# A change to a kernel

A Trainium2 kernel in raw Bass. Each change is traced through the code before it is run; then its result is given, and at the end why.

## The inputs

From the reference program:

~~~python
D_MODEL = 1024
BATCH = 1
SEQ = 512
DEPTH = 2
DEC_BATCH = 1
DEC_SEQ = 64
PAST_LEN = 128
CHUNK = 64
ML_HEADS = 4
ML_DH = 128
ML_W = ML_HEADS * ML_DH
SG_GROUPS = 4
SG_CHUNK = 128
SG_W = 512
SG_GDIM = SG_W // SG_GROUPS
SW_HEADS = 8
SW_KV = 2
SW_REP = SW_HEADS // SW_KV
SW_DH = 64
SW_W = SW_HEADS * SW_DH
SW_KVW = SW_KV * SW_DH
WINDOW = 128
WIN_CHUNKS = WINDOW // CHUNK
BAND = (WIN_CHUNKS + 1) * CHUNK
ROPE_THETA = 10000.0
FFN_HIDDEN = 2816
N_BRANCH = 3
EPS = 1e-6
SPLIT_SIZES = (ML_W, ML_W, ML_W, ML_W, ML_HEADS, ML_HEADS, SG_W, SG_W, SW_W, SW_KVW, SW_KVW, N_BRANCH * D_MODEL)
D_IN = 4 * ML_W + 2 * ML_HEADS + 2 * SG_W + SW_W + 2 * SW_KVW + N_BRANCH * D_MODEL
kernel_name = 'hybrid_mlstm_gmlp_swa_stream_step'
~~~

The reference program's inputs, by name, type and shape:

~~~text
x_prompt: float32 [1, 512, 1024]
x_sample: float32 [1, 64, 1024]
c_prompt: float32 [1, 1024]
c_sample: float32 [1, 1024]
state_mlstm_C: float32 [2, 1, 4, 128, 128]
state_mlstm_n: float32 [2, 1, 4, 128]
state_mlstm_m: float32 [2, 1, 4]
cache_swa_k: float32 [2, 1, 128, 2, 64]
cache_swa_v: float32 [2, 1, 128, 2, 64]
w_ada: float32 [2, 1024, 6144]
b_ada: float32 [2, 6144]
g_pre_mix: float32 [2, 1024]
g_post_mix: float32 [2, 1024]
g_pre_ffn: float32 [2, 1024]
g_post_ffn: float32 [2, 1024]
w_in: float32 [2, 1024, 6920]
b_igate: float32 [2, 4]
b_fgate: float32 [2, 4]
ln_v_g: float32 [2, 512]
ln_v_b: float32 [2, 512]
w_spatial: float32 [2, 4, 128, 128]
b_spatial: float32 [2, 4, 128]
swa_sinks: float32 [2, 8]
w_br_mlstm: float32 [2, 512, 1024]
w_br_gmlp: float32 [2, 512, 1024]
w_br_swa: float32 [2, 512, 1024]
w_out: float32 [2, 1024, 1024]
w_ffn_in: float32 [2, 1024, 5632]
w_ffn_out: float32 [2, 2816, 1024]
~~~

## The kernel

This version passes the check below. Parts that the changes do not touch are left out, as marked.

~~~python
import numpy as np
import concourse.bass as bass
from concourse import mybir
from contextlib import ExitStack
DEPTH, D, SEQ, DSEQ, PAST = 2, 1024, 512, 64, 128
T = SEQ + DSEQ
HALF = T // 2
KT_ = D // 128
MLH, SGG, SWH, SWD = 4, 4, 8, 64
FFN = 2816
EPS = 1e-6
NTT = SEQ // 128
C_Q, C_K, C_V, C_MO, C_IF, C_SU, C_SV, C_WQ, C_WK, C_WV, C_GL = (
    0, 512, 1024, 1536, 2048, 2056, 2568, 3080, 3592, 3720, 3848)
BLOCKS = (6, 5, 5, 6)
NB, PLAINP = len(BLOCKS), 4
LASTB = NB - 1
SPAIRS = [b - PLAINP * (c == 0) for c, b in enumerate(BLOCKS)]
NSP = sum(SPAIRS)
WH = 512
PRODUCTS = ("p1", "p5", "p6", "p2", "p7", "p3", "p4")
SUMW = 100
SLOT = 8 * 136
NEG = -1.0e30
ML_SCALE, SW_SCALE = 128 ** -0.5, 64 ** -0.5
WOFF = {0: 0, 1: 512, 3: 896, 2: 1024, 4: 1280}
CO = {}
_at = 0
for _n, _w in (("ident", 128), ("mneg", 128), ("ones", 128), ("perm", 128), ("cos", T),
               ("sin", T), ("m1", 256), ("sel", 512)):
    CO[_n] = (_at, _at + _w)
    _at += _w
NCONST, NFIRST = _at, CO["perm"][0]
def constants():
    c = np.zeros((128, NCONST), np.float32)
    def put(n, a):
        c[:a.shape[0], CO[n][0]:CO[n][1]] = a
    p = np.arange(128)
    put("ident", np.eye(128, dtype=np.float32))
    swap = np.where(p % 64 < 32, p + 32, p - 32)
    perm = np.zeros((128, 128), np.float32)
    perm[swap, p] = 1.0
    put("perm", perm)
    put("mneg", np.where(p[:, None] <= p[None, :], 0.0, NEG).astype(np.float32))
    put("ones", np.ones((128, 128), np.float32))
    pos = np.concatenate([np.arange(SEQ), PAST + np.arange(DSEQ)]).astype(np.float32)
    inv = (np.float32(10000.0) ** (-np.arange(32, dtype=np.float32) / np.float32(32))).astype(np.float32)
    ang = (inv[p % 32][:, None] * pos[None, :]).astype(np.float32)
    put("cos", np.cos(ang))
    put("sin", np.sin(ang) * np.where(p % 64 < 32, -1.0, 1.0)[:, None].astype(np.float32))
    k = np.arange(256)
    late = p[:, None] >= 64
    put("m1", np.where((late & (k[None] < 64)) | (~late & (k[None] >= 192)), NEG, 0.0).astype(np.float32))
    sel = np.zeros((128, 4, 128), np.float32)
    for h in range(4):
        sel[h, h] = 1.0
    put("sel", sel.reshape(128, 512))
    return c
SWA = [(t, g) for t in range(NTT + 1) for g in range(2)]
HALVES = 12
ADA_IN = {(0, a): 0 for a in range(HALVES)}
ADA_IN.update({(1, a): 0 if a in (0, 1, 2, 3, 8) else 1 for a in range(HALVES)})
BACK_IN = {**ADA_IN, (1, 8): 1}
# ... lines 64 to 69 stand in the diff
             "fo0_1": (1, (2,), (0, 1)), "fo1_1": (1, (3,), (2,)), "fo2_1": (1, (), (3,))},
         1: {"qk4": (1, (4,), (8, 9)), "qk5": (1, (5,), (4,)), "wvif": (1, (6,), (5,)), "qk6": (1, (7,), (6,)),
             "wk": (1, (), (7,)), "fo0_4": (1, (), (10, 11))}}
NOTHING = (0, (), ())
def mod(lm, a):
    return f"mod{lm}_{a}"
def mback(lm, a):
    return f"mback{lm}_{a}"
def start_order(l):
    if l == 0:
        return ["par", "n1b", mod(0, 0), mback(0, 0)]
    return ["n1b", mod(*IN_P2[:1], IN_P2[1][1])]
def after(l, name):
    lm, mods, backs = AFTER[l].get(name, NOTHING)
    return [mod(lm, a) for a in mods] + [mback(lm, a) for a in backs]
def qk_order(l):
    out = [f"qk{i}" for i in range(STREAM[l])] + (["mdq"] if l == 0 else [])
    for i in range(STREAM[l], 8):
        if i == 6:
            out += ["wvif0", "wvif1", "wvif2"] + after(l, "wvif") + ["gt1", "gt2"]
        out += [f"qk{i}"] + after(l, f"qk{i}") + (["wst", "ckt"] if (l, i) == (0, 4) else [])
    return out + ["wk"] + after(l, "wk")
def with_squares(tile, p):
    out = []
    for i in range(8):
        out += [f"{tile}{i}"] + ([f"{p}q{i - 1}"] if 2 <= i < 7 else []) + ([f"{p}q6"] if i == 6 else [])
    return out
HPAIRS = [(nm, n) for nm in ("v", "mo", "wq", "su", "sv") for n in (0, 2)]
NHP = len(HPAIRS)
MIX = ["hc", "hr", "gt3", "kt0", "vt0", "vt1", "cm0", "kt1", "cm1", "vt2", "kt2", "cm2", "vt3", "kt3", "cm3"]
def _a(h):
    return [f"a1_{h}", f"a2_{h}", f"a3_{h}"]
def _b(h):
    return [f"b1_{h}"], [f"b2_{h}"]
def swa_slot(i):
    return (["pv%d" % (i - 2)] if 0 <= i - 2 < len(SWA) else []) + \
        (["tp%d" % (i - 1)] if 0 <= i - 1 < len(SWA) else []) + (["sc%d" % i] if i < len(SWA) else [])
for _h in range(4):
    MIX += _a(_h)[:1] + (_b(_h - 1)[1] if _h else []) + _a(_h)[1:] + _b(_h)[0]
MIX += _b(3)[1] + ["r4", "r0", "r1", "ko", "r2", "r3", "svt0", "svt1", "sc0"]
BRANCHES = (("ml", 0, 0), ("sw", 2, 1), ("sg", 1, 0))
PLAIN1 = 3
GPAIRS = [(1, n) for n in range(2 * PLAIN1, 8, 2)] + [(2, n) for n in range(0, 8, 2)]
NGP = len(GPAIRS)
Z_AFTER, Z_LATE = {0: (0, 1)}, {0: (2, 3)}
_s = 1
for _b_, (_nm, _g, _set) in enumerate(BRANCHES):
    for _n in range(0, 8, 2):
        if (_b_, _n) in GPAIRS:
            _p = GPAIRS.index((_b_, _n))
            MIX += [f"ga{_p}", f"gb{_p}"]
            if (_b_, _n) == (2, 6):
                MIX += [f"br2_{_i}" for _i in range(4, 8)]
            elif (_b_, _n) != (2, 4):
                MIX += [f"br{_b_}_{_n}", f"br{_b_}_{_n + 1}"]
            continue
        for _e in (f"g{_b_}_{_n}", f"g{_b_}_{_n + 1}"):
            MIX.append(_e)
            if (_b_, _n, _e[-1]) == (0, 0, "0"):
                MIX += ["svt2", "svt3"]
            if _b_ == 0:
                MIX += swa_slot(_s)
                _s += 1
        if _b_ == 1:
            MIX += [f"z{_i}" for _i in Z_AFTER.get(_n, ())]
        MIX += [f"br{_b_}_{_n}", f"br{_b_}_{_n + 1}"]
        if _b_ == 1:
            MIX += [f"z{_i}" for _i in Z_LATE.get(_n, ())]
        if _b_ == 0:
            MIX += swa_slot(_s)
            _s += 1
MIX += with_squares("wo", "p1")
MERGED = (0, 4, 1, 5, 2, 6, 3, 7)
def ffn_order(l):
    lm, (a, b) = IN_P1[l]
    out = ["p1s", mod(lm, a), "p1t", "p1b", "n2b", mod(lm, b)]
    out += [f"fi0_{i}" for i in range(2 * PLAINP)]
    for c in range(NB):
        out += [f"fs{c}_{u}" for u in range(4)]
        for i in range(8):
            out += [f"fo{c}_{i}"] + after(l, f"fo{c}_{i}")
            if l == 0:
                out += {(2, 2): ["par+", "wst+"], (LASTB, 0): ["ckt+"]}.get((c, i), [])
# ... lines 153 to 155 left out
    return out + (["p2s", mod(IN_P2[0], IN_P2[1][0]), "p2t", "p2b"] if l == 0 else ["p2s", "gk7"])
# ... lines 157 to 159 left out
G = {n: i for i, n in enumerate(ORDER)}
assert len(G) == len(ORDER)
UNITS = 4
def unit_turns():
    unit, turn, turns = {}, {}, [0] * UNITS
    first = G[1, f"fo{NB - 1}_0"]
    ring, at, others = list(range(UNITS)), 0, 0
    for i, (l, n) in enumerate(ORDER):
# ... lines 168 to 207 left out
CHUNK_OF.update({f"fo{_c}_{i}": P_FO + 8 * _c + i for _c in range(NB) for i in range(8)})
_plain = [n for n in ORDER if n[1] not in CHUNK_OF and n[1][:3] not in ("p1q", "p2q", "wvi", "fs0", "fs1", "fs2", "fs3") and n[1][:2] not in ("ga", "gb", "hc", "hr")]
PLAIN = {n: i for i, n in enumerate(_plain)}
RAW_LOADS = [NCH // 2 + 1, NCH // 2]
K_OF = {P_FO + 8 * c + i: nb for c, nb in enumerate(BLOCKS) for i in range(8)}
# ... lines 213 to 222 left out
def slots():
    last, out, prior = {0: -2, 1: -1, 5: None}, {}, {}
    for l in range(DEPTH):
        for p in range(P_FO):
# ... lines 227 to 234 left out
            s = FIXED.get(p, min((0, 1) + extras(l, p), key=lambda x: (last[x], x)))
# ... lines 236 to 247 left out
def build(nc, A, O, XD):
# ... lines 249 to 252 left out
    with ctx:
# ... lines 254 to 299 left out
        r = overlay("yg_region", 16 * T,
# ... lines 301 to 308 left out
                    [(f"{o}_{x}", [128, WH], f32r) for o in ("s4", "a22") for x in ("hi", "lo")],
# ... lines 310 to 317 left out
        OPND.update({o: (r[f"{o}_hi"], r[f"{o}_lo"]) for o in ("s4", "a22")})
# ... lines 319 to 338 left out
        VT, MO, WQ, KALL, ADA = r["v_tok"], r["mo_su"], r["wq"], r["kall"], r["ada"]
# ... lines 340 to 365 left out
        GOPND["a22"] = GA22H, r["g_a22_lo"]
# ... lines 367 to 372 left out
        MODS = sb("mod", [128, DEPTH, 6, 8, 2])
# ... lines 374 to 396 left out
        ADA_BUF = [ADA[:, 0, :], ADA[:, 1, :], ADA2[:, :], ADA3[:, :],
# ... lines 398 to 431 left out
        WEIGHTS = {"p1": "a11", "p5": "s1", "p6": "s2", "p2": "a12", "p7": "s3", "p3": "s4", "p4": "a22"}
# ... lines 433 to 437 left out
        RAWB = {"a11": RAW[0][:, 0:WH], "a12": RAW[0][:, WH:2 * WH], "a21": RAW[1][:, 0:WH], "a22": RAW[1][:, WH:2 * WH]}
# ... lines 439 to 443 left out
        H_OPERANDS = ("a11", "s1", "s2", "a12", "s3", "s4", "a22")
# ... lines 445 to 461 left out
        def q1(l, c, r):
            return unit(l, f"fs{c}_1")[:, 512 * (r % 2):512 * (r % 2) + HALF]
# ... lines 464 to 475 left out
        ada_loaded = [sem(f"ada_loaded{s}") for s in range(5)]
# ... lines 477 to 490 left out
        def nth(s, l, k=0):
            per, credit = rate[id(s)]
            return l * per + (k + (1 + credit))
        def before(s, l, k):
            return l * rate[id(s)][0] + (k + 1)
        proj_free = event("proj_free", 1, 1)
        x_ready = event("x_ready", 16)
        go_ready = event("go_ready", 16)
        osq_ready = event("osq_ready", 16)
        gsq_ready = event("gsq_ready", 16)
        acc1_added = event("acc1_added", 12)
        root1_ready = event("root1_ready", 2)
        u_ready = event("u_ready", 2)
        r1_used = event("r1_used", 2)
        root2_ready = event("root2_ready", 2)
        rstd2_ready = event("rstd2_ready", 2)
        merged2 = event("merged2", 8, 2)
        var_ready = event("var_ready", 1)
        dev_ready = event("dev_ready", 1)
        hs_ready = event("hs_ready", 16)
        hh_ready = event("hh_ready", 24)
        hl_ready = event("hl_ready", 24)
        if_ready = event("if_ready", 1)
        pair_tokens = event("pair_tokens", 2)
        nabs_ready = event("nabs_ready", 1)
        sp_ready = event("sp_ready", 1)
        m_ready = event("m_ready", 1)
        rows_ready = event("rows_ready", 1)
        d_ready = event("d_ready", 4)
        w_ready = event("w_ready", 4)
        yh_ready = event("yh_ready", 8)
        yl_ready = event("yl_ready", 8)
        rope_ready = event("rope_ready", 5)
        ln_ready = event("ln_ready", 5)
        hf_ready = event("hf_ready", 8)
        prod_ready, o_preset = event("prod_ready", 6), event("o_preset", 8)
        t_sum, t_hi, t_lo, t_lo_pool = (event(n, k) for n, k in (("t_sum", 4), ("t_hi", 4), ("t_lo", 3), ("t_lo_pool", 1)))
        s_raw = {b: sem(f"s_raw_{b}") for b in ("a11", "a12", "a21", "a22")}
        s_ahi, s_alo, s_sum, s_hi, s_lo, s_prod, s_e, s_c22, s_silu, s_u, s_y = (sem(n) for n in (
            "s_ahi", "s_alo", "s_sum", "s_hi", "s_lo", "s_prod", "s_e", "s_c22", "s_silu", "s_u", "s_y"))
        g_raw = {b: sem(f"g_raw_{b}") for b in ("a11", "a12", "a21", "a22")}
        g_ahi, g_alo, g_sum, g_hi, g_lo, g_prod, g_kept, g_c22, g_tanh = (sem(n) for n in (
            "g_ahi", "g_alo", "g_sum", "g_hi", "g_lo", "g_prod", "g_kept", "g_c22", "g_tanh"))
        gt_sum, gt_hi, gt_lo = (event(n, k) for n, k in (("gt_sum", 8), ("gt_hi", 4), ("gt_lo", 4)))
        h_raw = {b: sem(f"h_raw_{b}") for b in ("a11", "a12", "a21", "a22")}
        h_ahi, h_alo, h_sum, h_shi, h_slo, h_prod, h_kept, h_c22, h_first, h_last = (sem(n) for n in (
            "h_ahi", "h_alo", "h_sum", "h_shi", "h_slo", "h_prod", "h_kept", "h_c22", "h_first", "h_last"))
        ht_sum, ht_hi, ht_lo = (event(n, k) for n, k in (("ht_sum", 8), ("ht_hi", 4), ("ht_lo", 4)))
        x_spilled, x_back = sem("x_spilled"), sem("x_back")
        NS = len(SWA)
        mx_ready = event("mx_ready", NS)
        ex_ready = event("ex_ready", NS)
        pn_ready = event("pn_ready", NS)
        oh_ready = event("oh_ready", NS)
        gh_ready = event("gh_ready", 22)
        gl_ready = event("gl_ready", 22, 2)
        zb_ready = event("zb_ready", 4)
        c_stored, o_stored, ln_loaded, n_rows = sem("c_stored"), sem("o_stored"), sem("ln_loaded"), sem("n_rows")
        def done_by(name):
            return chunk_used if name in CHUNK_OF else group_done
        def done(l, name, i=0):
            if name in CHUNK_OF:
                return l * NCH + (i + (CHUNK_OF[name] + 3))
            return i + (PLAIN[l, name] + 1)
        def unit_of(l, name):
            return unit_free[UNIT[l, name]]
        def empty(l, name, i=0):
            return i + (TURN[l, name] + 1)
        def read(l, name, i=0):
            return i + (TURN[l, name] + 2)
        def apart(l, a, b):
            return UNIT[l, a] != UNIT[l, b]
        def ada_slot(lm, a):
            if lm and a in IN_P2[1]:
                return 2 + IN_P2[1].index(a)
            return int(a in (1, 4, 6, 11)) if lm else {0: 3, 1: 0, 2: 1, 3: 4}.get(a, a % 2)
        def staged(lm, a):
# ... lines 568 to 574 stand in the diff
        def gate_product(n, p):
            return 7 * n + PRODUCTS.index(p) + 1
        def h_product(n, p):
            return 7 * n + PRODUCTS.index(p) + 1
        def h_place_free(eng, l, q, o):
            i = 7 * q + H_OPERANDS.index(o)
            if i < 4:
                eng.wait_ge(chunk_used, last_in(l, (1 - i // 2,)))
            else:
                eng.wait_ge(h_prod, l * (7 * NHP) + (i - 3))
        def h_first_done(eng, l, q):
            if q == NHP - 1:
                eng.wait_ge(unit_of(l, "hr"), read(l, "hr"))
            else:
                eng.wait_ge(h_first, l * (NHP - 1) + (q + 1))
        def h_second_done(eng, l, q):
            if q == NHP - 1:
                eng.wait_ge(unit_of(l, "hc"), read(l, "hc"))
            else:
                eng.wait_ge(h_last, l * (NHP - 1) + (q + 1))
        def h_tile_done(eng, l, nm, i):
            (h_second_done if i % 2 else h_first_done)(eng, l, HPAIRS.index((nm, i - i % 2)))
        def spairs(l, c):
            return l * NSP + sum(SPAIRS[:c])
        def fo_used(l, c, i):
            return l * NCH + (P_FO + 8 * c + i + 3)
        def plain_used(l, slots):
            return l * NCH + max(p for p in range(P_FFN, P_FO) if SLOT_OF[l, p] in slots) + 3
        FO_AFTER = {0: "p6", 1: "p2", 2: "p3", 3: "p4"}
        def vrows(l):
            return l * (16 * VROW_DMAS) + 16 * VROW_DMAS
        def params(l):
            return l * (16 * PARAM_DMAS) + 16 * PARAM_DMAS
        def split_count(l, pos):
            return l * NCH + (pos + 3)
        def load_vectors(eng, lp):
            def row(name):
                return A[name][ds(lp, 1)]
            eng.dma_start(VROWS[0:48, :], row("b_ada").rearrange("l (k p) -> (l k) p", p=128)).then_inc(vrow_loaded, 16)
            for i, nm in enumerate(("g_pre_mix", "g_post_mix", "g_pre_ffn", "g_post_ffn")):
                eng.dma_start(VROWS[48 + 8 * i:56 + 8 * i, :],
                              row(nm).rearrange("l (k p) -> (l k) p", p=128)).then_inc(vrow_loaded, 16)
# ... lines 617 to 622 stand in the diff
            def __call__(self):
                self.n += 1
                return 1
            def all(self):
                return self.n
        block = ctx.enter_context(nc.Block())
        @block.sync
        def _(sp):
            sp.dma_start(CST[:, 0:NFIRST], A["consts"][:, 0:NFIRST]).then_inc(consts_loaded, 16)
            def input_tile(t):
                if t < NTT:
                    sp.dma_start(XIO[:, t, :], A["x_prompt"][0, t * 128:(t + 1) * 128, :]).then_inc(x_loaded[t], 16)
                else:
                    sp.dma_start(XIO[64:128, NTT, :], A["x_sample"][0, :, :]).then_inc(x_loaded[NTT], 16)
            for t in (0, NTT, 1, 2, 3):
                input_tile(t)
            part_load(sp, 0, 0)
            for l in range(DEPTH):
                def ada_after(lm, a, older):
                    nm = mod(lm, older)
                    sp.wait_ge(done_by(nm), done(ADA_IN[lm, older], nm))
                    part_load(sp, lm, a)
                def load(s, pos, dst, src):
                    sp.wait_ge(chunk_split, l * NCH + (pos + 1))
                    sp.dma_start(dst, src).then_inc(raw_loaded[s], 16)
                w_in = A["w_in"][ds(l, 1)].rearrange("l (k p) c -> p (l k) c", p=128)
                def cols(s, pos, src, c):
                    load(s, pos, RAW[s][:, 0:1024].rearrange("p (k c) -> p k c", k=8), src[:, :, ds(c, 128)])
                def par(dst, src, **how):
                    sp.dma_start(dst, src, **how).then_inc(param_loaded, 16)
                def load_params(lp):
                    def row(name):
                        return A[name][ds(lp, 1)]
                    par(WSP, row("w_spatial").rearrange("l g p r -> p (l g) r"))
                    par(CKR, row("cache_swa_k").rearrange("l b k g d -> (l b k) (g d)"))
                    par(CV[:, :], row("cache_swa_v").rearrange("l b k g d -> (l b k) (g d)"))
                    par(BSP[:, :], row("b_spatial").rearrange("l g p -> l (g p)").to_broadcast([128, 512]))
                    par(BIF[:, 0:4], row("b_igate").to_broadcast([128, 4]))
                    par(BIF[:, 4:8], row("b_fgate").to_broadcast([128, 4]))
                    par(SINK[:, :], row("swa_sinks").to_broadcast([128, 8]))
                    par(C0N[:, :, 0:128], row("state_mlstm_C").rearrange("l b h d e -> d (l b h) e"))
                    par(C0N[:, :, 128:129], row("state_mlstm_n").rearrange("l b h (d o) -> d (l b h) o", o=1),
                        allow_slow_non_contiguous=True)
                    par(M0[:, :], row("state_mlstm_m").rearrange("l b (h o) -> (l b h) o", o=1))
                def gate_blocks_read(o, n):
                    if o != "a21":
                        sp.wait_ge(g_alo, 3 * n + {"a11": 1, "a12": 2, "a22": 3}[o])
                    sp.wait_ge(g_sum, 4 * n + (4 if o == "a12" else 3))
                def gate_block(o, p, g, n, pos):
                    t, k0 = int(o[1] == "2"), 4 * (o[2] == "2")
                    if (BRANCHES[2][1], n) == (g, 6):
                        gate_blocks_read(o, l * NGP + p - 1)
                    else:
                        if p:
                            gate_blocks_read(o, l * NGP + p - 1)
                        sp.wait_ge(chunk_split, split_count(l, pos - 1 if (pos - 1) % 2 == t else pos - 2))
                    sp.dma_start(RAWB[o].rearrange("p (k c) -> p k c", k=4),
                                 w_in[:, k0:k0 + 4, ds(C_GL + g * D + (n + t) * 128, 128)]).then_inc(g_raw[o], 16)
                def gate_branch(pos, p, w_br, n):
                    for o in ("a21", "a22") if pos % 2 else ("a11", "a12"):
                        gate_blocks_read(o, l * NGP + p)
                    load(pos % 2, pos, RAW[pos % 2][:, 0:1024].rearrange("p (k c) -> p k c", k=4),
                         w_br[:, :, ds(n * 128, 256)])
                if l == 0:
                    cols(0, 0, w_in, 0)
                    cols(1, 1, w_in, 128)
                    part_load(sp, 0, 1)
                    cols(0, 2, w_in, 2 * 128)
                    part_load(sp, 0, 2)
                    part_load(sp, 0, 3)
                    cols(1, 3, w_in, 3 * 128)
                    sp.dma_start(CST[:, NFIRST:], A["consts"][:, NFIRST:]).then_inc(tables_loaded, 16)
                    load_params(0)
                    cols(0, 4, w_in, 4 * 128)
                    for i in range(2):
                        sp.wait_ge(part_done, i + 1)
                        part_load(sp, 0, 4 + i)
                else:
# ... lines 701 to 703 left out
                    for nm in (("cos", "sin"), ("sel", "sel")):
                        x = slice(CO[nm[0]][0], CO[nm[1]][1])
                        sp.dma_start(CST[:, x], A["consts"][:, x]).then_inc(tables_loaded, 16)
# ... lines 707 to 712 left out
                def h_blocks_read(o, n):
                    if o != "a21":
                        sp.wait_ge(h_alo, 3 * n + {"a11": 1, "a12": 2, "a22": 3}[o])
                    sp.wait_ge(h_sum, 4 * n + {"a11": 3, "a21": 3, "a12": 4, "a22": 1}[o])
# ... lines 717 to 726 left out
                load(0, P_WVIF, r0[:, :, 0:128], w_in[:, :, C_WV:C_WV + 128])
                sp.dma_start(r0[:, :, 128:136], w_in[:, :, C_IF:C_IF + 8]).then_inc(raw_loaded[0], 16)
                spill_x()
                if l == 1:
                    sp.wait_ge(chunk_used, done(1, "qk1"))
                    part_load(sp, 1, 5)
                for i, nm in enumerate(("qk6", "qk7", "wk")):
                    if l == 1 and i < 2:
                        ada_after(1, 6 + i, 4 + i)
                    if l == 0:
                        ada_after(0, 6 + i, 4 + i)
                        if i == 2:
                            ada_after(0, 9, 7)
                    pos = CHUNK_OF[nm]
                    cols(pos % 2, pos, w_in, C_WK if nm == "wk" else int(nm[-1]) * 128)
                if l == 0:
                    ada_after(0, 10, 8)
                    ada_after(0, 11, 9)
                for q, (nm, n) in enumerate(HPAIRS):
                    c = {"v": C_V, "mo": C_MO, "wq": C_WQ, "su": C_SU, "sv": C_SV}[nm] + n * 128
                    for o in ("a11", "a21", "a12", "a22"):
                        h_block(o, q, c)
                for b, (nm, g, _) in enumerate(BRANCHES):
                    w_br = A[{"ml": "w_br_mlstm", "sg": "w_br_gmlp", "sw": "w_br_swa"}[nm]][ds(l, 1)] \
                        .rearrange("l (k p) c -> p (l k) c", p=128)
                    for n in range(0, 8, 2):
                        pos = PAIR_AT[b, n]
                        if (b, n) in GPAIRS:
                            p = GPAIRS.index((b, n))
                            for o in (("a11", "a12", "a21", "a22") if pos % 2 == 0 else ("a21", "a22", "a11", "a12")):
                                gate_block(o, p, g, n, pos)
                            if (b, n) == (2, 4):
                                continue
                            if (b, n) == (2, 6):
                                gate_branch(pos - 1, p, w_br, 4)
                            gate_branch(pos, p, w_br, n)
                            continue
                        for e in range(2):
                            if (b, n) == (0, 0):
                                for o in ("a21", "a22") if e else ("a11", "a12"):
                                    h_blocks_read(o, l * NHP + NHP - 1)
                            cols((pos + e) % 2, pos + e, w_in, C_GL + g * D + (n + e) * 128)
                        if (b, n) == (0, 4):
                            sp.wait_ge(x_spilled, l * 16 + 16)
                            sp.wait_ge(chunk_used, done(l, "g0_0"))
                            sp.dma_start(X[:, :, :].rearrange("p k c -> p (k c)"), XD).then_inc(x_back, 16)
                        load(pos % 2, pos + 2, RAW[pos % 2][:, 0:1024].rearrange("p (k c) -> p k c", k=4),
                             w_br[:, :, ds(n * 128, 256)])
                w_out = A["w_out"][ds(l, 1)].rearrange("l (k p) c -> p (l k) c", p=128)
                for i in range(0, 4):
                    for s in range(2):
                        cols(s, i * 2 + (P_WO + s), w_out, i * 256 + s * 128)
                lm, (a, b) = IN_P1[l]
                sp.wait_ge(g_prod, 7 * NGP * (l + 1))
                part_load(sp, lm, a)
                sp.wait_ge(merged2, nth(merged2, l, 7))
                part_load(sp, lm, b)
                if l == 0:
                    load_vectors(sp, 1)
                    load_params(1)
                w_fi = A["w_ffn_in"][ds(l, 1)].rearrange("l (k p) c -> p (l k) c", p=128)
                w_fo = A["w_ffn_out"][ds(l, 1)].rearrange("l (k p) c -> p (l k) c", p=128)
                def block_load(b, n, j):
                    k0, c = 4 * (b[2] == "2"), (FFN if b[1] == "1" else 0) + j * 128
                    sp.dma_start(RAWB[b].rearrange("p (k c) -> p k c", k=4), w_fi[:, k0:k0 + 4, ds(c, 128)]).then_inc(s_raw[b], 16)
                def blocks_read(b, n):
                    if b == "a11":
                        sp.wait_ge(s_alo, 3 * n + 1)
                    elif b == "a12":
                        sp.wait_ge(s_alo, 3 * n + 2)
                    elif b == "a22":
                        sp.wait_ge(s_alo, 3 * n + 3)
                    sp.wait_ge(s_sum, 4 * n + (4 if b == "a12" else 3))
                for j in range(PLAINP):
                    for s in range(2):
                        cols(s, P_FFN + 2 * j + s, w_fi, j * 128 + s * FFN)
                j0 = 0
# ... lines 804 to 819 stand in the diff
                            for b in ("a11", "a12") if i == 0 else ("a21", "a22"):
                                blocks_read(b, n0 + SPAIRS[c] - 1)
                            sp.dma_start(RAW[p % 2][:, 0:nb * 128].rearrange("p (k c) -> p k c", k=nb),
                                         w_fo[:, j0:j0 + nb, ds(i * 128, 128)]).then_inc(raw_loaded[p % 2], 16)
                        else:
                            load(p % 2, p, RAW[p % 2][:, 0:nb * 128].rearrange("p (k c) -> p k c", k=nb),
                                 w_fo[:, j0:j0 + nb, ds(i * 128, 128)])
                        if (l, c) == (0, LASTB) and i in (3, 5):
                            sp.wait_ge(s_prod, 7 * NSP)
                            part_load(sp, 1, IN_P2[1][i == 5])
                    j0 += nb
            for t in range(NTT + 1):
                sp.wait_ge(x_out_added, t + 1)
                if t < NTT:
                    sp.dma_start(O["y_prompt"][0, t * 128:(t + 1) * 128, :], XTOK[:, t, :]).then_inc(out_done, 16)
                else:
                    sp.dma_start(O["y_sample"][0, :, :], XSTOK[64:128, :]).then_inc(out_done, 16)
            sp.wait_ge(out_done, 16 * (NTT + 1))
        @block.gpsimd
        def _(pool):
            pool.wait_ge(consts_loaded, 16)
            for l in range(DEPTH):
                def split(pos):
                    s = pos % 2
                    size = SLOT if pos == P_WVIF else 128 * K_OF.get(pos, 8)
                    loads = pos // 2 + 1 + (s == 0 and pos >= P_WVIF)
                    hi, lo = (x[:, 0, 0:size] for x in weights(l, pos, 1, size))
                    pool.wait_ge(raw_loaded[s], l * (16 * RAW_LOADS[s]) + 16 * loads)
                    if P_BR <= pos < P_BR + 3:
                        pool.wait_ge(h_prod, (l + 1) * (7 * NHP) - (4, 2, 0)[pos - P_BR])
                    elif PRIOR[l, pos] is not None:
                        pool.wait_ge(chunk_used, PRIOR[l, pos] + 3)
                    elif l == 0 and pos <= 4:
                        pool.wait_ge(x_in_t, NTT + 2)
                        pool.wait_ge(root2_ready, nth(root2_ready, 0))
                    else:
                        pool.wait_ge(group_done, done(0, mod(1, 3)))
                    pool.tensor_tensor(hi, RAW[s][:, 0:size],
                                       ONES[:, 0:1].to_broadcast([128, size]), ALU.mult).then_inc(chunk_hi, 1)
                    pool.wait_ge(chunk_hi, l * NCH + (pos + 1))
                    pool.tensor_tensor(lo, RAW[s][:, 0:size], hi.bitcast(f32),
                                       ALU.subtract).then_inc(chunk_split, 1)
                if l == 0:
                    pool.wait_ge(chunk_split, split_count(0, 3))
                    pool.wait_ge(hl_ready, nth(hl_ready, 0, 7))
                def gate_block_lo(o, p):
                    hi, lo = GOPND[o]
                    pool.wait_ge(g_ahi, 3 * (l * NGP + p) + {"a11": 1, "a12": 2, "a22": 3}[o])
                    pool.tensor_tensor(lo[:, :], RAWB[o], hi[:, :].bitcast(f32), ALU.subtract).then_inc(g_alo, 1)
                def h_block_lo(o, q):
                    hi, lo, _ = h_place(q, o)
                    pool.wait_ge(h_ahi, 3 * (l * NHP + q) + {"a11": 1, "a12": 2, "a22": 3}[o])
                    pool.tensor_tensor(lo, RAWB[o], hi.bitcast(f32), ALU.subtract).then_inc(h_alo, 1)
                for pos in range(4 * (l == 0), P_BR):
                    split(pos)
                for q in range(NHP):
                    for o in ("a11", "a12", "a22"):
                        h_block_lo(o, q)
                for pos in range(P_BR, PAIR_AT[GPAIRS[0]]):
                    if pos == P_BR + 2:
                        pool.wait_ge(pn_ready, nth(pn_ready, l, 0))
                    split(pos)
                for p, (b, n) in enumerate(GPAIRS):
                    for o in ("a11", "a12", "a22"):
                        gate_block_lo(o, p)
                    if (b, n) != (2, 4):
                        for pos in range(PAIR_AT[b, n] - ((b, n) == (2, 6)), PAIR_AT[b, n] + 1):
                            split(pos)
                for pos in range(P_WO, P_FO):
                    split(pos)
                def block_lo(o, n):
                    hi, lo = OPND[o]
                    pool.wait_ge(s_ahi, 3 * n + {"a11": 1, "a12": 2, "a22": 3}[o])
                    pool.tensor_tensor(lo[:, :], RAWB[o], hi[:, :].bitcast(f32), ALU.subtract).then_inc(s_alo, 1)
                def out_split(c, i):
                    pos, size = P_FO + 8 * c + i, 128 * BLOCKS[c]
                    s = pos % 2
# ... lines 897 to 906 left out
                for c in range(NB):
# ... lines 908 to 914 left out
                    for n in range(n0, n0 + SPAIRS[c]):
                        block_lo("a22", n)
# ... lines 917 to 922 left out
        def _(pe):
# ... lines 924 to 937 left out
            for l in range(DEPTH):
# ... lines 939 to 959 left out
                def out_group(c, i, nb, mh, ml, moving=None, between=None, ks=None):
                    name, pos = f"fo{c}_{i}", P_FO + 8 * c + i
                    o, wh, wl = halves(l, name), FOH[i % 4], FOL[i % 4]
                    for k in range(nb) if ks is None else ks:
# ... lines 964 to 967 left out
                        for a, mv, begins in ((wh, mh, True), (wh, ml, False), (wl, mh, False)):
                            if k == nb - 1 and a is wl and (ks is None or i == 1):
                                if i < 7 and follower(name)[1] == f"fo{c}_{i + 1}":
# ... lines 971 to 988 left out
                def group_begins(c, i):
# ... lines 990 to 992 left out
                    else:
                        pe.wait_ge(unit_of(l, f"fo{c}_{i}"), empty(l, f"fo{c}_{i}"))
                def product_begins(c, r, p):
                    n = spairs(l, c) + r
                    if p == "p1":
                        pe.wait_ge(s_alo, 3 * n + 1)
                        if r == 0:
                            pe.wait_ge(unit_of(l, f"fs{c}_1"), empty(l, f"fs{c}_1"))
# ... lines 1001 to 1050 left out
                def stream(names, pos, ready, between=None, order=range(8)):
                    for x, k in enumerate(order):
                        pe.wait_ge(hh_ready, nth(hh_ready, l, ready + x))
                        for e, nm in enumerate(names):
# ... lines 1055 to 1062 left out
                        for e, nm in enumerate(names):
# ... lines 1064 to 1109 left out
                def gathered(p):
                    tile = f"fo{LASTB}_6" if p == "p2" else "wo6"
# ... lines 1112 to 1133 left out
                def sums(p, fill=None):
                    j, tile = 8 * (p == "p2"), f"fo{LASTB}_7" if p == "p2" else "wo7"
# ... lines 1136 to 1157 left out
                def out_tokens(k):
                    pe.wait_ge(unit_of(l, f"fo{LASTB}_{k}"), read(l, f"fo{LASTB}_{k}"))
                    token_tiles(f"gk{k}", OMID[:, k, :])
                def modulate(lm, a, ks=range(8)):
                    nm, s = mod(lm, a), ada_slot(lm, a)
                    if ks[0] == 0:
                        pe.wait_ge(ada_loaded[s], ada_loads(lm, a))
                        pe.wait_ge(unit_of(l, nm), empty(l, nm))
                    wv = ADA_BUF[s].rearrange("p (k c) -> p k c", k=8)
# ... lines 1167 to 1172 left out
                def modulation_back(lm, a):
                    nm, source = mback(lm, a), mod(lm, a)
                    home = ADA_IN[lm, a]
# ... lines 1176 to 1178 left out
                def quarter(q):
                    o, s = unit(0, "mdq"), ada_slot(0, q)
                    pe.wait_ge(ada_loaded[s], ada_loads(0, q))
# ... lines 1182 to 1186 left out
                    wv = ADA_BUF[s].rearrange("p (k c) -> p k c", k=8)
# ... lines 1188 to 1255 left out
                def parts_after(name):
                    lm, mods, backs = AFTER[l].get(name, NOTHING)
# ... lines 1258 to 1261 left out
                if l == 0:
# ... lines 1263 to 1267 left out
                    pe.wait_ge(unit_of(0, mod(0, 0)), empty(0, mod(0, 0)))
# ... lines 1269 to 1347 left out
                def h_products(q, *xs):
                    for i, x in enumerate(xs):
# ... lines 1350 to 1533 left out
                def sw_transposes(i):
# ... lines 1535 to 1540 left out
                    for a, (c0, c1) in enumerate(((0, 128), (128, 256))[:1 if t == 0 else 2]
# ... lines 1542 to 1545 left out
                def sw_output(i):
# ... lines 1547 to 1560 left out
                    for odd in range(2):
                        o = unit(l, nm)[64 * odd:64 * odd + 64, 0:2 * n].rearrange("p (r c) -> p r c", r=2)
                        for x, (st, a, kk) in enumerate(parts):
# ... lines 1564 to 1641 left out
                def gate_pair(p):
                    gate_begins(p, "p1")
                    for i, x in enumerate(PRODUCTS):
# ... lines 1645 to 1655 left out
                for n in range(0, 8, 2):
# ... lines 1657 to 1663 left out
                    for g in Z_AFTER.get(n, ()):
# ... lines 1665 to 1669 left out
                    for g in Z_LATE.get(n, ()):
# ... lines 1671 to 1698 left out
                for c, nb in enumerate(BLOCKS):
# ... lines 1700 to 1702 left out
                    for i in range(8):
                        x = gathered("p2")
                        nm = f"fo{c}_{i}"
# ... lines 1706 to 1736 left out
        def _(act):
            step = Steps()
            act.dma_start(TS[0:8, 0, 0:128], A["c_prompt"].rearrange("b (k p) -> (b k) p", p=128)).then_inc(c_loaded, 16)
            act.dma_start(TS[8:16, 0, 0:128], A["c_sample"].rearrange("b (k p) -> (b k) p", p=128)).then_inc(c_loaded, 16)
# ... lines 1741 to 1755 left out
            for l in range(DEPTH):
                MOD = MODS[:, l]
                def row(name):
                    return A[name][ds(l, 1)]
# ... lines 1760 to 1777 left out
                def preset(k):
                    nm, older = f"fo{LASTB}_{k}", f"fo{LASTB - 1}_{k}"
# ... lines 1780 to 1782 left out
                def post_tile(p, k):
                    j, nm = 8 * (p == "p2") + k, f"wo{k}" if p == "p1" else f"fo{LASTB}_{k}"
# ... lines 1785 to 1825 left out
                def modulation_tile(lm, a):
                    nm = mod(lm, a)
                    home = ADA_IN[lm, a]
                    act.wait_ge(done_by(nm), done(home, nm))
                    if a >= 2 and (lm, a) != (0, 2):
                        x = STAGED_BEFORE.get((lm, a), a - 2)
# ... lines 1832 to 1835 left out
                def modulation_tiles(name):
                    lm, mods, _ = AFTER[l].get(name, NOTHING)
# ... lines 1838 to 1918 left out
                def after_p6(q):
                    h_keep(2, q)
                    h_block_high("a22", q)
# ... lines 1922 to 1955 left out
                for j, (a, b) in enumerate(((0, SEQ), (SEQ, T))):
# ... lines 1957 to 1967 left out
                def store_states(h):
                    act.wait_ge(unit_of(l, f"cm{h + 1}"), read(l, f"cm{h + 1}"))
                    for j, w in enumerate(("prompt", "sample")):
                        act.dma_start(O[f"C_{w}"][ds(l, 1), 0, h:h + 2].rearrange("l h d e -> (l d) h e"),
                                      COUT[:, h:h + 2, j, 0:128]).then_inc(c_stored, 16)
                def store_rows():
                    act.wait_ge(n_rows, l + 1)
                    for j, w in enumerate(("prompt", "sample")):
# ... lines 1976 to 2135 left out
                def gate_block_high(o, p):
                    n = l * NGP + p
                    act.wait_ge(g_raw[o], 16 * (n + 1))
                    if p:
                        act.wait_ge(g_prod, gate_product(n - 1, {"a11": "p1", "a12": "p2", "a22": "p4"}[o]))
# ... lines 2141 to 2189 left out
                for o, i in (("a11", 1), ("a12", 2), ("a22", 3)):
# ... lines 2191 to 2193 left out
                for p, bn in enumerate(GPAIRS):
# ... lines 2195 to 2214 left out
                    if p + 1 < NGP:
                        gate_block_high("a22", p + 1)
# ... lines 2217 to 2244 left out
                def block_high(o, c, r):
                    n = spairs(l, c) + r
                    act.wait_ge(s_raw[o], 16 * (n + 1))
                    if r or o == "a11":
                        if n:
                            act.wait_ge(s_prod, nth_product(n - 1, {"a11": "p1", "a12": "p2", "a22": "p4"}[o]))
# ... lines 2251 to 2307 left out
                for c in range(NB):
                    plain = PLAINP * (c == 0)
                    for r in range(SPAIRS[c]):
# ... lines 2311 to 2313 left out
                        block_high("a22", c, r)
# ... lines 2315 to 2339 left out
                    for i in range(8 if c < LASTB else 0):
                        nm = f"fo{c}_{i}"
# ... lines 2342 to 2374 left out
        def _(dve):
# ... lines 2376 to 2405 left out
            for i, ring in enumerate((gl_ready, merged2)):
                dve.memset(BN[:, i:i + 1], 0.0).then_inc(ring, 2)
            for l in range(DEPTH):
# ... lines 2409 to 2433 left out
                def parts_back(name):
                    lm, _, backs = AFTER[l].get(name, NOTHING)
# ... lines 2436 to 2496 left out
                def lo(w, k):
                    if (lh, w, k) == (1, 0, 0):
                        nm = mod(IN_P2[0], IN_P2[1][1])
# ... lines 2500 to 2506 left out
                def post_products(k):
                    nm, sq, j = f"fo{LASTB}_{k}", f"p2q{k}", 8 + k
# ... lines 2509 to 2528 left out
                def post_tile(p, k):
                    last = (l, p) == (DEPTH - 1, "p2")
                    j, nm = 8 * (p == "p2") + k, f"wo{k}" if p == "p1" else f"fo{LASTB}_{k}"
# ... lines 2532 to 2640 left out
                def h_weights(i, q):
                    n = l * NHP + q
                    if i == 1:
                        dve.wait_ge(h_raw["a21"], 16 * (n + 1))
                        dve.wait_ge(h_raw["a22"], 16 * (n + 1))
                        x = RAWB["a21"], RAWB["a22"], ALU.add
# ... lines 2647 to 2650 left out
                    elif i == 3:
                        x = RAWB["a11"], RAWB["a21"], ALU.subtract
# ... lines 2653 to 2757 left out
                for j, c in enumerate((SEQ - 1, T - 1)):
# ... lines 2759 to 3076 left out
                for n in range(0, 8, 2):
                    for e in range(2):
                        slot(x - 3, ln_work.get(x))
# ... lines 3080 to 3082 left out
                    slot(x - 3, ln_work.get(x))
# ... lines 3084 to 3095 left out
                def gate_weights(i, p):
# ... lines 3097 to 3099 left out
                    if i == 1:
                        dve.wait_ge(g_raw["a21"], 16 * (n + 1))
                        dve.wait_ge(g_raw["a22"], 16 * (n + 1))
                        x = RAWB["a21"], RAWB["a22"], ALU.add
# ... lines 3104 to 3107 left out
                    elif i == 3:
                        x = RAWB["a11"], RAWB["a21"], ALU.subtract
# ... lines 3110 to 3138 left out
                for n in range(0, 2 * PLAIN1, 2):
                    for g in Z_AFTER.get(n, ()):
# ... lines 3141 to 3165 left out
                    for g in Z_LATE.get(n, ()):
# ... lines 3167 to 3172 left out
                for p, (b, n) in enumerate(GPAIRS):
# ... lines 3174 to 3220 left out
                def t_add(i, dst, a, b):
                    if i == 0:
                        lm, fill = IN_P1[l]
                        nm = mod(lm, fill[1])
                        dve.wait_ge(done_by(nm), done(ADA_IN[lm, fill[1]], nm))
# ... lines 3226 to 3243 left out
                def weight_sum(i, c, r):
                    n = spairs(l, c) + r
                    if i == 1:
                        dve.wait_ge(s_raw["a21"], 16 * (n + 1))
                        dve.wait_ge(s_raw["a22"], 16 * (n + 1))
# ... lines 3249 to 3252 left out
                        x = sum_bank(l, c, 0), RAWB["a21"], RAWB["a22"], ALU.add
# ... lines 3254 to 3257 left out
                    elif i == 3:
# ... lines 3259 to 3264 left out
                        x = S3SUM[:, :], RAWB["a11"], RAWB["a21"], ALU.subtract
# ... lines 3266 to 3316 left out
                for c, nb in enumerate(BLOCKS):
# ... lines 3318 to 3353 left out
                    for i in range(8 if c < LASTB else 0):
                        nm = f"fo{c}_{i}"
                        if c:
                            dve.wait_ge(unit_of(l, f"fo{c - 1}_{i}"), read(l, f"fo{c - 1}_{i}"))
# ... lines 3358 to 3404 left out
_INS = ["x_prompt", "x_sample", "c_prompt", "c_sample", "state_mlstm_C", "state_mlstm_n", "state_mlstm_m",
        "cache_swa_k", "cache_swa_v", "w_ada", "b_ada", "g_pre_mix", "g_post_mix", "g_pre_ffn", "g_post_ffn",
# ... lines 3407 to 3414 left out
def ada_parts(w):
    parts = w.reshape(DEPTH, 8, 128, HALVES, 512).transpose(0, 3, 2, 1, 4).copy()
    shift_scale = w[0, :, 0:2048].reshape(8, 128, 2, 4, 256)
    parts[0, 0:4] = shift_scale.transpose(3, 1, 0, 2, 4).reshape(4, 128, 8, 512)
    return parts.reshape(DEPTH, HALVES, 128, 4096)
def kernel(**inputs):
# ... lines 3421 to 3426 left out
    for name in _INS:
        a = _np.ascontiguousarray(inputs[name])
        if name == "w_ada":
# ... lines 3430 to 3439 left out
~~~

## The check

Each version is built for the chip and then run in the instruction-level simulator with its race detector on. The run must end, and the outputs must be finite and agree with the reference within bounds. A version can fail by a data race, a semaphore race, a deadlock, NaN or inf, wrong values, a read of memory that it has not written, or a refusal by the build. The simulator fills memory that was never written with NaN and refuses most reads of bytes that still belong to an earlier tile. The race detector takes semaphore waits and drains, with what follows from them, as order. Queue order serves between TensorE's matmuls and transposes, except in the row-tile case below; on another engine it does not order a compute instruction's write after an earlier compute instruction's read, whatever the distance. It also counts as data races, when nothing orders them, two engines on one PSUM bank and 32-partition quadrant, reads included; two matmuls from different row tiles of one tiling mode into one bank and quadrant; and two Pool instructions in which different Q7 cores both read or both write the same 16 partitions, the cores being counted from each operand's start partition. A wait on an engine's compute instruction covers its earlier compute instructions. Most reads of SBUF or PSUM bytes last written under another tensor's name are refused, padding included.

## Change 1, to the kernel above

~~~diff
--- before.py
+++ after.py
@@ -64,6 +64,7 @@
 STAGED_BEFORE = {(1, 4): 8, (1, 5): 9, (1, 8): 2, (1, 9): 3}
 IN_P1 = {0: (1, (0, 1)), 1: (1, (10, 11))}
 IN_P2 = (1, (8, 9))
+IN_PIECES, PIECES = ((1, 2), (1, 3)), 8
 STREAM = {0: 3, 1: 4}
 AFTER = {0: {"qk3": (0, (4,), ()), "qk4": (0, (5,), (4,)), "qk5": (0, (6,), (5,)), "wvif": (0, (7,), (6,)),
              "qk6": (0, (8, 9), (7,)), "qk7": (0, (10,), (8, 9)), "wk": (0, (11,), (10, 11)),
@@ -568,7 +569,7 @@
             return a % 2
         def ada_loads(lm, a):
             s = ada_slot(lm, a)
-            return 16 * sum(1 for x in range(lm + 1) for y in range(HALVES)
+            return 16 * sum(PIECES if (x, y) in IN_PIECES else 1 for x in range(lm + 1) for y in range(HALVES)
                             if ada_slot(x, y) == s and (x, y) <= (lm, a))
         def nth_product(n, p):
             return 7 * n + PRODUCTS.index(p) + 1
@@ -617,6 +618,9 @@
         def part_load(eng, lm, a):
             s = ada_slot(lm, a)
             eng.dma_start(ADA_BUF[s], A["w_ada"][lm, a]).then_inc(ada_loaded[s], 16)
+        def part_piece(eng, lm, a, i):
+            s, w = ada_slot(lm, a), 4096 // PIECES
+            eng.dma_start(ADA_BUF[s][:, i * w:i * w + w], A["w_ada"][lm, a][:, i * w:i * w + w]).then_inc(ada_loaded[s], 16)
         class Steps:
             def __init__(self):
                 self.n = 0
@@ -804,16 +808,18 @@
                 for c, nb in enumerate(BLOCKS):
                     n0, plain = spairs(l, c), PLAINP * (c == 0)
                     for r in range(SPAIRS[c]):
-                        for b in ("a11", "a12", "a21", "a22") if r == 0 else ("a11", "a21", "a12", "a22"):
+                        for i, b in enumerate(("a11", "a12", "a21", "a22") if r == 0 else ("a11", "a21", "a12", "a22")):
                             if r == 0:
                                 pos = P_FO + 8 * c - (2 if b[1] == "1" else 1)
                                 sp.wait_ge(chunk_split, split_count(l, pos))
                             else:
                                 blocks_read(b, n0 + r - 1)
                             block_load(b, n0 + r, j0 + plain + r)
-                        if r == 1:
-                            for a in AFTER[l].get(f"fo{c}_1", NOTHING)[1]:
-                                ada_after(1, a, a - 1)
+                            if r in (1, 2):
+                                for a in AFTER[l].get(f"fo{c}_1", NOTHING)[1]:
+                                    if (r, i) == (1, 0):
+                                        sp.wait_ge(done_by(mod(1, a - 1)), done(ADA_IN[1, a - 1], mod(1, a - 1)))
+                                    part_piece(sp, 1, a, 4 * (r - 1) + i)
                     for i in range(8):
                         p = P_FO + 8 * c + i
                         if i < 2:
~~~

### Trace

1. The hunks in order.
 - Hunk 1 adds `IN_PIECES = ((1, 2), (1, 3))` and `PIECES = 8`.
 - Hunk 2 alters `ada_loads`: the parts (1, 2) and (1, 3) now count eight transfers each. This sets the waits on `ada_loaded[s]`.
 - Hunk 3 adds `part_piece`: one DMA on the SP queue of 4096 // 8 = 512 columns of `ADA_BUF[s]`, adding 16 to `ada_loaded[s]`.
 - Hunk 4 turns the loop over `b` into an `enumerate`. It replaces the `ada_after(1, a, a - 1)` that followed r == 1 with pieces issued inside the block loop when `r in (1, 2)`, index `4 * (r - 1) + i`.

2. Slots of the two parts. `ada_slot(1, 2)`: 2 is not in `IN_P2[1]` = (8, 9), so the value is int(2 in (1, 4, 6, 11)) = 0. `ada_slot(1, 3)` is also 0. Slot 0 is used in layer-index 0 by a = 1 (from the dictionary) and by a = 4, 6, 8, 10 (a % 2 = 0), while 0, 2 and 3 map to slots 3, 1 and 4. With lm = 1 it is used by a = 0, 2, 3, 5, 7, 10.

3. Expected totals. `ada_loads(1, 0)`: five parts plus one, 16 * 6 = 96, the same as before. `ada_loads(1, 2)`: 5 + 1 + 8 = 14 transfers, 224; before the change it was 112. `ada_loads(1, 3)`: 22 transfers, 352. `ada_loads(1, 5)` comes to 23 transfers, 368. Slots 1 to 4 hold no piece part, so their totals do not move.

4. Geometry of a piece. `ADA_BUF[s][:, i * w:i * w + w]` with w = 512 gives columns 0:512 for i = 0 and 3584:4096 for i = 7. The source `A["w_ada"][lm, a]` is [128, 4096] from `ada_parts`, so both sides are [128, 512] with 128 partitions outermost. Eight pieces with i = 0..7 cover the buffer exactly, with no overlap. Each is a plain DMA with no cast that is visible, legal on the SP queue. Several pieces in flight share one semaphore; "DMA: Bandwidth & Descriptors" of the Trainium skill warns that a partial count does not tell which transfer landed. The reader waits for the full sum, so the warning would not bite if all eight were issued.

5. Are all eight issued? The pieces come out of `for r in range(SPAIRS[c])` under `if r in (1, 2)`. The entries that can match `f"fo{c}_1"` are in `AFTER[0]`: `"fo0_1": (1, (2,), (0, 1))`, `"fo1_1": (1, (3,), (2,))` and `"fo2_1": (1, (), (3,))`. So part 2 belongs to c = 0 and part 3 to c = 1.
 `SPAIRS = [b - PLAINP * (c == 0) ...]` with `BLOCKS = (6, 5, 5, 6)` and `PLAINP = 4` gives [2, 5, 5, 6].

6. Trips for l = 0, c = 0, range(2):
 - r = 0: four block loads, no piece.
 - r = 1, i = 0: wait for `mod(1, 1)`, then piece 4 * 0 + 0 = 0. i = 1, 2, 3: pieces 1, 2, 3.
 - r = 2 does not exist. Pieces 4 to 7 of part (1, 2) are never issued.
 For c = 1, range(5): r = 1 would give pieces 0 to 3 of part (1, 3), r = 2 pieces 4 to 7, and r = 3, 4 none. That part would be complete if reached.

7. What `ada_loaded[0]` reaches. Before c = 0: parts (0, 1), (0, 4), (0, 6), (0, 8), (0, 10), (1, 0), which is 96. The printed body of `ada_after` shows only its wait; counting each call as one part load is the generous reading. Four pieces add 64, giving 160. The PE's `modulate(1, 2)` has `pe.wait_ge(ada_loaded[s], ada_loads(lm, a))`, that is 160 >= 224, which does not hold.

8. Can a later load fill the missing 64? That would give wrong data instead of a stop. After c = 0, r = 1, SP issues the `fo0_i` weight loads, then c = 1, r = 0 blocks, then at r = 1 the first block load. None raises `ada_loaded[0]`; the loads of `IN_P2` come only at `(l, c) == (0, LASTB)` and use slots 2 and 3.
 Then comes `sp.wait_ge(done_by(mod(1, a - 1)), ...)` with a = 3, that is the completion of `mod1_2` itself. `mod1_2` has no place in the printed `CHUNK_OF` uses, so this is `group_done` at `PLAIN[0, "mod1_2"] + 1`, raised by PE only past the group that stands at the wait of step 7. `ffn_order` places `mod1_2` straight after `fo0_1`, and SP may even stop earlier on weights PE has not consumed. Either way nothing reaches 224.

9. The cycle: PE holds at `ada_loaded[0] >= 224`; SP, the only queue with printed loads of this part, holds at or before a wait that needs PE to finish `mod1_2`. The other engines then run out of PE results and `out_done` is never reached. No schedule avoids it, since the count is fixed by the program text.

10. Is the reuse of slot 0 ordered for the pieces that are issued? The former contents are part (1, 0). The one wait at (r, i) = (1, 0) is on `mod1_1`. `ffn_order(0)` puts `mod1_0` before `mod1_1`, and "TensorE: Matmul & The Clock Gate" states that matmuls complete in program order, so the reads of (1, 0) are over. Later pieces follow that wait on the same issuing sequencer. No race there.

11. Layer 1: `AFTER[1]` has `"fo0_4"` and no printed `fo{c}_1` key, so `NOTHING` gives an empty tuple and no piece. The shadowing of `i` by the `enumerate` is harmless: `for i in range(8)` rebinds it afterwards, and the block order is as before.

12. Weighing. Piece layout, reuse of the slot and the sums for part (1, 3) close. One fault stands and it is certain: c = 0 has only two streamed pairs, so half of part (1, 2) is never requested while its reader waits for all eight pieces. The forecast is a kernel that stops at `modulate(1, 2)` behind `fo0_1` in layer 0, with SP caught behind it.

Verdict before the run: it deadlocks (chance of passing: 2 in 100).

### Result

The version deadlocked.

~~~text
DeadlockException: Deadlock detected!
simulate(): machine quiescent with 9 timeline(s) still parked — deadlock:
  Core 0: SP waits for PL, PL waits for PE, PE waits for SP.
  Core 0: SP is stuck at I-459 (DMACopy, kernel.py:795): chunk_split (Sem107) is 60 and must be >= 61. PL I-1685 (TensorTensor, kernel.py:912) would add 1, but comes 1 instruction after I-1683, where PL is stuck; 109 more instructions would add to it.
  Core 0: PL is stuck at I-1683 (TensorTensor, kernel.py:909): chunk_used (Sem109) is 56 and must be >= 57. PE I-8220 (Matmult, kernel.py:985) would add 1, but comes 74 instructions after I-8142, where PE is stuck; 113 more instructions would add to it.
  Core 0: PE is stuck at I-8142 (EventSemaphore, just before kernel.py:1175): ada_loaded0 (Sem110) is 160 and must be >= 224. SP I-470 (DMACopy, kernel.py:623) would add 16, but comes 6 instructions after I-459, where SP is stuck; 10 more instructions would add to it.
  Core 0: ACT is stuck at I-20018 (EventSemaphore, just before kernel.py:1840): group_done (Sem100) is 120 and must be >= 121. PE I-8174 (Matmult, kernel.py:1175) would add 1, but comes 32 instructions after I-8142, where PE is stuck; 140 more instructions would add to it.
  Core 0: DVE is stuck at I-24081 (TensorCopy, kernel.py:2437): group_done (Sem100) is 120 and must be >= 122. PE I-8174 (M
~~~

## Trying a fix

Steps 6 and 7 found it: PE stands at I-8142 with `ada_loaded0` 160 instead of 224, four pieces of 16 short, because `SPAIRS[0]` is 2. SP's I-470, six instructions beyond I-459, belongs to a later part. The repair must issue pieces 4 to 7 at r == 1.

~~~diff
--- before.py
+++ after.py
@@ -820,5 +820,6 @@
                                     if (r, i) == (1, 0):
                                         sp.wait_ge(done_by(mod(1, a - 1)), done(ADA_IN[1, a - 1], mod(1, a - 1)))
-                                    part_piece(sp, 1, a, 4 * (r - 1) + i)
+                                    for k in range(r - 1, 2 if r == SPAIRS[c] - 1 else r):
+                                        part_piece(sp, 1, a, 4 * k + i)
                     for i in range(8):
                         p = P_FO + 8 * c + i
~~~

For c = 0, r == 1 is the last pair, so each block is followed by pieces i and 4 + i: eight pieces, 96 + 128 = 224. For c = 1 the ranges give k = 0 at r == 1 and k = 1 at r == 2, as before, reaching 352. All pieces follow the wait on `mod(1, a - 1)` and are disjoint. The remaining risk is the earlier wait on `mod1_2`, now after the first block of c = 1, r == 1, which the deadlock hid. Chance of passing: 90 in 100.

The patched version passed the check.

The run confirms that all eight pieces fit at c = 0 and that the wait on `mod1_2` after the first block of c = 1, r == 1 closes no cycle; it was not run on a chip. The patch cures the fault, giving up the spread over two trips at c = 0. "must issue pieces 4 to 7 at r == 1" is too strong: issuing them at r == 0 with the wait on `mod(1, a - 1)` moved ahead of them, or setting `PIECES` to 4 and dropping r == 2, would also make the count.

## Why change 1 failed

The rule comes from the code: a wait on `ada_loaded[s]` needs as many transfers issued as `ada_loads` counts for it, whatever the trip count of the loop that issues them. Before the change `ada_after` issued each of the parts (1, 2) and (1, 3) as one DMA, counted once, at r == 1, a trip that every c has.

A chip would hang too: the Trainium skill's "Debugging Trainium Hangs" names unsatisfiable semaphore waits as a cause (not run on a chip).

The trace in hindsight. One remark in step 7 and one in step 12 are false, and neither changes the forecast. Steps 5 and 6 decided it, and they hold.

Step 7 says that the printed body of `ada_after` shows only its wait. That is false: the body also has `part_load(sp, lm, a)`, so one load per call is what the code says. Step 12 says that the sums for part (1, 3) close. The loop does hold all eight of its pieces, but the count on `ada_loaded[0]` runs on from part (1, 2), so it would have been 64 short there as well, 288 instead of 352. Step 8 left open where SP stops. The message puts SP at a wait on `chunk_split`, before the one on `mod1_2`. The patched version leaves the totals of step 3 as they were and passes, which bears them out.

To carry over. When one transfer is cut into pieces issued inside an existing loop, count the pieces for each trip count with which that loop issues them and compare the sum with what the reader's semaphore wait expects.
